# A change to a kernel

A Trainium2 kernel in raw Bass. Each change is traced through the code before it is run; then its result is given, and at the end why.

## The inputs

From the reference program:

~~~python
D_MODEL = 1024
BATCH = 1
SEQ = 512
DEPTH = 1
DEC_BATCH = 8
DEC_SEQ = 4
PAST_LEN = 4096
PAGE_SIZE = 128
HEAD_DIM = 64
MIX_WIDTH = D_MODEL
ML_WIDTH = D_MODEL // 4
ML_HEADS = ML_WIDTH // HEAD_DIM
ML_CHUNK = 64
LRU_WIDTH = D_MODEL // 4
LRU_BLOCKS = LRU_WIDTH // HEAD_DIM
LRU_C = 8.0
CONV_W = 4
NSA_WIDTH = MIX_WIDTH - ML_WIDTH - LRU_WIDTH
NSA_HEADS = NSA_WIDTH // HEAD_DIM
NSA_KV_HEADS = 2
NSA_REP = NSA_HEADS // NSA_KV_HEADS
NSA_KV_WIDTH = NSA_KV_HEADS * HEAD_DIM
CMP_BLK = 32
CMP_HID = 2 * HEAD_DIM
SLC_BLK = 64
N_SEL = 16
WINDOW = 512
WIN_QBLK = 128
SEL_QBLK = 128
FORCE_BONUS = 100.0
XA_HEADS = 4
XA_HEAD_DIM = 128
XA_INNER = XA_HEADS * XA_HEAD_DIM
N_MEM = 256
N_GROUPS = 4
EXP_PER_GROUP = 4
N_EXPERTS = N_GROUPS * EXP_PER_GROUP
EXP_FF = 256
TOP_FINE = 2
EPS = 1e-6
NEG = -1e30
IN_NAMES = ('ml_q', 'ml_k', 'ml_v', 'ml_o', 'ml_i', 'ml_f', 'lru_x', 'lru_g', 'nsa_q', 'k_cmp', 'v_cmp', 'k_slc', 'v_slc', 'k_win', 'v_win', 'nsa_gate')
~~~

The reference program's inputs, by name, type and shape:

~~~text
x_prompt: float32 [1, 512, 1024]
x_sample: float32 [8, 4, 1024]
cache_nsa_kv: float32 [1, 320, 128, 4, 2, 64]
state_nsa_win: float32 [1, 8, 512, 2, 2, 64]
state_mlstm_C: float32 [1, 8, 4, 64, 64]
state_mlstm_n: float32 [1, 8, 4, 64]
state_mlstm_m: float32 [1, 8, 4]
state_rglru_h: float32 [1, 8, 256]
state_rglru_conv: float32 [1, 8, 3, 256]
cache_mem_kv: float32 [1, 8, 256, 2, 4, 128]
page_table: int32 [8, 32]
mem_prompt: float32 [1, 256, 1024]
norm_mix: float32 [1, 1024]
w_in: float32 [1, 1024, 2848]
ml_i_bias: float32 [1, 4]
ml_f_bias: float32 [1, 4]
conv_w: float32 [1, 4, 256]
conv_b: float32 [1, 256]
lru_wa: float32 [1, 4, 64, 64]
lru_ba: float32 [1, 256]
lru_wx: float32 [1, 4, 64, 64]
lru_bx: float32 [1, 256]
lru_lambda: float32 [1, 256]
phi_w1: float32 [1, 2, 2048, 128]
phi_b1: float32 [1, 2, 128]
phi_w2: float32 [1, 2, 128, 64]
cmp_pos: float32 [1, 2, 32, 64]
mix_norm: float32 [1, 1024]
w_out: float32 [1, 1024, 1024]
norm_xa: float32 [1, 1024]
norm_mem: float32 [1, 1024]
xa_wq: float32 [1, 1024, 512]
xa_wkv: float32 [1, 1024, 1024]
xa_wo: float32 [1, 512, 1024]
norm_ffn: float32 [1, 1024]
router_gw: float32 [1, 1024, 4]
router_gb: float32 [1, 4]
router_ew: float32 [1, 1024, 16]
router_eb: float32 [1, 16]
exp_w_gate: float32 [1, 16, 1024, 256]
exp_w_up: float32 [1, 16, 1024, 256]
exp_w_down: float32 [1, 16, 256, 1024]
final_norm: float32 [1024]
~~~

## The kernel

This version passes the check below. Parts that the changes do not touch are left out, as marked.

~~~python
from contextlib import ExitStack
import numpy as np
import concourse.bass as bass
from concourse import mybir
F32 = mybir.dt.float32
I32 = mybir.dt.int32
F32R = mybir.dt.float32r
ALU = mybir.AluOpType
ACT = mybir.ActivationFunctionType
AX = mybir.AxisListType.X
P = 128
D = 1024
KT = D // P
TP = 512
NB, ST = 8, 4
TS = NB * ST
NT = TP + TS
QT = TP // P
HD = 64
MLH = 4
G, REP = 2, 4
PAGE, PAST = 128, 4096
NPB = PAST // PAGE
CT = PAST // 256
NCB = PAST // 32
PCB = TP // 32
WIN = 512
XH, XD, NM = 4, 128, 256
NE, FF = 16, 256
NOV = (2 * NT) // (P + 1)
NSL = NE + NOV
# ... lines 32 to 34 left out
RING = 4
# ... lines 36 to 116 left out
    def __init__(self, eng, sem, base=0):
        self.eng, self.sem, self.base, self.n = eng, sem, base, 0
# ... lines 119 to 134 left out
def build(nc, I, O, K):
    with ExitStack() as ctx:
        sem = Semaphores(nc)
        def sb(name, shape, dt=F32):
            return ctx.enter_context(nc.sbuf_tensor(name, shape, dt))
# ... lines 140 to 145 left out
        ring = sb("ring", [P, RING, KT, P])
        yT = sb("yT", [P, KT, NT])
        memtok = sb("memtok", [P, 2, 2 * XH * XD])
        def const(name, rows=P):
# ... lines 150 to 152 left out
        w_loaded = [sem(f"w_loaded{u}") for u in range(RING)]
# ... lines 154 to 231 left out
        def norm_act(act, k, x, out, width=NT, after=None):
# ... lines 233 to 242 left out
            act.activation(stdt[:, 0:w], sums[0][:, 0:w], ACT.Sqrt, bias=const("eps"),
                           scale=1.0 / D).then_inc(std_ready, 1)
# ... lines 245 to 288 left out
        out_dma = sem("out_dma")
        stores = [0]
        def store(eng, dst, src, scattered=False):
            stores[0] += 16
            return eng.dma_start(dst, src, allow_slow_non_contiguous=scattered).then_inc(out_dma, 16)
# ... lines 294 to 299 left out
        x_flat = xT[:, :, :].rearrange("p k n -> p (k n)")
        x_dram = nc.dram_tensor("x_dram", (P, KT * NT), F32).ap()
        rows_dram = nc.dram_tensor("rows_dram", (NSL * P, D), F32).ap()
        zero_ready, zeroed = sem("zero_ready"), sem("zeroed")
# ... lines 304 to 307 left out
        TK, TV, TOKKV = 0, 2, 4
        TGATE = 10
        with ExitStack() as c1:
# ... lines 311 to 321 left out
            with block:
                @block.sync
                def _(sp):
# ... lines 325 to 335 left out
                    for n in range(NPT):
# ... lines 337 to 350 left out
                        for dst, m, src in cols:
                            sp.dma_start(ring[:, u, :, dst:dst + m], w[:, :, src:src + m]).then_inc(w_loaded[u], 16)
                    sp.wait_ge(turned_out, 10)
                    sp.dma_start(x_dram, x_flat).then_inc(x_saved, 16)
                    w = I["xa_wkv"][0].rearrange("(k p) n -> p k n", p=P)
                    for n in range(8):
                        slot_free(sp, "mem", n // RING, n % RING)
                        sp.dma_start(ring[:, n % RING, :, :], w[:, :, P * n:P * n + P]).then_inc(w_loaded[n % RING], 16)
                    sp.wait_ge(x_saved, 16)
                @block.gpsimd
                def _(pool):
                    for n, s_ in enumerate(w_done + w_split + out_taken):
                        pool.memset(spare[0:1, n:n + 1], 0.0).then_inc(s_, RING // 2)
                    rows = [(V_MIX, I["norm_mix"][0]), (V_XA, I["norm_xa"][0]), (V_MEM, I["norm_mem"][0]),
                            (V_FFN, I["norm_ffn"][0]), (V_FIN, I["final_norm"]), (V_CB, I["conv_b"][0]),
                            (V_BA, I["lru_ba"][0]), (V_BX, I["lru_bx"][0]), (V_LAM, I["lru_lambda"][0]),
                            (V_Y, I["mix_norm"][0, 0:512])]
                    for at, v in rows:
                        n = v.shape[0] // P
                        pool.dma_start(vecs[at:at + n, :], v.rearrange("(k p) -> k p", p=P)).then_inc(vecs_here, 16)
                    for g in range(G):
                        pool.dma_start(vecs[V_Y + 4:V_Y + 8, 64 * g:64 * g + 64],
                                       I["mix_norm"][0, 512 + 256 * g:768 + 256 * g]
                                       .rearrange("(r d) -> r d", r=REP)).then_inc(vecs_here, 16)
                    pool.dma_start(vecs[V_CW:V_CW + 8, :], I["conv_w"][0].rearrange("j (k p) -> (j k) p", p=P))\
                        .then_inc(vecs_here, 16)
                    pool.dma_start(vecs[V_PB:V_PB + 2, :], I["phi_b1"][0]).then_inc(vecs_here, 16)
# ... lines 378 to 401 left out
                def _(act):
                    act.wait_ge(rest_here, 16)
                    act.wait_ge(turned_out, 15)
                    norm_act(act, 0, xT, hT)
                    norm_act(act, 1, mT, hmT, NM)
                    with act.Fori(0, NPT // RING) as it:
                        for u in (0, 2):
                            output_here(act, "in", it, u)
                            act_copy(act, pT[:, bass.ds(it * RING + u, 1), :].rearrange("p a n -> p (a n)"), 0)\
                                .then_inc(out_taken[0], 1)
                    for n in range(0, 8, 2):
                        output_here(act, "mem", n // RING, n % RING)
                        act_copy(act, memkv[:, n, :], 0, NM).then_inc(out_taken[0], 1)
                @block.vector
                def _(dve):
# ... lines 417 to 432 left out
                    def take_in(it, n):
                        if n % 2:
                            output_here(dve, "in", it, n)
                            dve_copy(dve, pT[:, bass.ds(it * RING + n, 1), :].rearrange("p a n -> p (a n)"), 1)\
                                .then_inc(out_taken[1], 1)
                    split_and_take(dve, NPT // RING, split_in, take_in)
                    def split_mem(it, u):
                        split_weights(dve, "mem", it, u, wparts)
                    def take_mem(it, n):
                        if n % 2:
                            output_here(dve, "mem", it, n)
                            dve_copy(dve, memkv[:, bass.ds(it * RING + n, 1), :].rearrange("p a n -> p (a n)"), 1, NM)\
# ... lines 445 to 447 left out
        tok = mixed.enter_context(nc.sbuf_tensor("tok", [P, QT, 11, P], F32))
        toks = mixed.enter_context(nc.sbuf_tensor("toks", [TS, 11, P], F32))
        gate_p = mixed.enter_context(nc.sbuf_tensor("gate_p", [P, QT, 24], F32))
        gate_s = mixed.enter_context(nc.sbuf_tensor("gate_s", [TS, 24], F32))
        lru_state = mixed.enter_context(nc.sbuf_tensor("lru_state", [32, 256], F32))
        lruT = mixed.enter_context(nc.sbuf_tensor("lruT", [P, 2, 32], F32))
        state_here, tok_turned = sem("state_here"), sem("tok_turned")
        tok_copied = [sem("tok_copied_act"), sem("tok_copied_dve")]
        to_turn = [T_K, T_K + 1, T_V, T_V + 1, T_KC, T_VC, T_KS, T_VS, T_KW, T_VW, T_GT]
        groups = []
        for q in range(QT + 1):
            at, rows = (P * q, P) if q < QT else (TP, TS)
            for j in range(0, len(to_turn), 4):
                part = to_turn[j:j + 4]
                dst = tok[:, q, j:j + len(part), :] if q < QT else toks[:, j:j + len(part), :]
                groups.append(([pT[:, t, at:at + rows] for t in part], rows, dst))
        for q in range(2):
# ... lines 465 to 500 stand in the diff
                    if n >= 4:
                        pe.wait_ge(tok_copied[n % 2], n // 2 - 1)
                    for i, src in enumerate(srcs):
                        mm = pe.transpose(work[n % 4][0:rows, P * i:P * i + P], src, ident)
                    mm.then_inc(tok_turned, 1)
                pe.wait_ge(state_here, 32)
                pe.wait_ge(tok_copied[0], len(groups) // 2 + len(groups) % 2 - 1)
                pe.wait_ge(tok_copied[1], len(groups) // 2)
                n = len(groups)
                for k in range(2):
                    mm = pe.transpose(work[n % 4][:, 32 * k:32 * k + 32], lru_state[:, P * k:P * k + P],
                                      ident[0:32, 0:32])
                mm.then_inc(tok_turned, 1)
            def copy_out(eng, par):
                for n, (srcs, rows, dst) in enumerate(groups):
                    if n % 2 == par:
# ... lines 517 to 519 left out
                        ins.then_inc(tok_copied[par], 1)
            @block.scalar
            def _(act):
                copy_out(act, 0)
                act.wait_ge(tok_copied[0], 8)
                act.wait_ge(tok_copied[1], 7)
                act.activation(gate_p[:, :, :], tok[:, :, TGATE, 0:24], ACT.Sigmoid)
                act.activation(gate_s[:, :], toks[:, TGATE, 0:24], ACT.Sigmoid)
            @block.vector
            def _(dve):
                copy_out(dve, 1)
                dve.wait_ge(tok_turned, len(groups) + 1)
                dve.tensor_copy(lruT[:, :, :],
                                work[len(groups) % 4][:, 0:64].rearrange("p (k c) -> p k c", k=2))
        with ExitStack() as c3:
            def t3(name, shape):
                return c3.enter_context(nc.sbuf_tensor(name, shape, F32))
            XP = TP + 3
# ... lines 538 to 544 stand in the diff
            hseq = t3("hseq", [P, 2, NT])
            lam = t3("lam", [P, 8, 2])
            hl = t3("hl", [P, 2, 9])
# ... lines 548 to 554 stand in the diff
            lam_in = sem("lam_in")
# ... lines 556 to 566 stand in the diff
                        store(sp, O["h_p"][0, :, cols], hlT[0:1, k, :])
# ... lines 568 to 581 stand in the diff
                    pe.wait_ge(conv_done, 1)
                    n = 0
                    for k in range(2):
                        for j in range(2):
                            if n >= 2:
                                pe.wait_ge(gates_done, n - 1)
                            pe.matmul(gemm_big[n % 2][:, :], wab[:, j, k, :], xc[:, k, 0:TP], start=True, stop=True)
                            pe.matmul(gemm_small[n % 2][:, 0:TS], wab[:, j, k, :], xc[:, k, TP:NT],
                                      start=True, stop=True).then_inc(lru_mm, 1)
# ... lines 591 to 598 left out
                def _(act):
# ... lines 600 to 602 left out
                    for k in range(2):
                        for j, (dst, bias) in enumerate(((gr, V_BA), (gi, V_BX))):
                            act.wait_ge(lru_mm, n + 1)
# ... lines 606 to 622 left out
                def _(dve):
# ... lines 624 to 675 left out
                    for k in range(2):
                        def step(x, t):
                            return x[:, k, TP:NT].rearrange("p (b t) -> p b t", t=ST)[:, :, t]
                        for t in range(ST):
# ... lines 680 to 683 left out
                    for k in range(2):
                        c.step(dve.tensor_copy(hl[:, k, 1:9],
                                               h[:, k, TP:NT].rearrange("p (b t) -> p b t", t=ST)[:, :, ST - 1]))
                        c.step(dve.tensor_copy(cl[:, k, 3:27].rearrange("p (b j) -> p b j", b=NB),
                                               xsam[:, k, :, ST:ST + 3]))
# ... lines 689 to 691 left out
                    dve.wait_ge(last_turned, 1)
                    dve.tensor_copy(hlT[:, :, :], work[0][0:9, 0:256].rearrange("p (k c) -> p k c", k=2))\
                        .then_inc(last_out, 1)
                    dve.tensor_copy(clT[:, :, :], work[1][0:27, 0:256].rearrange("p (k c) -> p k c", k=2))\
# ... lines 696 to 709 stand in the diff
            sg = t4("sg", [P, 2, NT])
# ... lines 711 to 722 stand in the diff
            vw = idle[:, 4 * TP:4 * TP + QT * MLH * (HD + 1)].rearrange("p (q h d) -> p q h d", q=QT, h=MLH)
            KM = idle[0:TS, 0:2 * TP].rearrange("p (j b d) -> p j b d", j=2, b=NB)
            dgs, Es, Ws = (t4(n, [TS, MLH, TS]) for n in ("dgs", "Es", "Ws"))
            vws = t4("vws", [TS, MLH, HD + 1])
            em = t4("em", [P, NT])
# ... lines 728 to 734 stand in the diff
                sem(f"ml_{n}") for n in ("mb", "dg", "e", "s", "w", "pv"))
            fin_mm, em_out, y_done = sem("ml_fin_mm"), sem("ml_em_out"), sem("ml_y")
            vw_ready, km_ready, cn_mm, cn_out, cp_mm, cp_out = (
                sem(f"ml_{n}") for n in ("vw", "km", "cn_mm", "cn_out", "cp_mm", "cp_out"))
            cn_scaled = sem("ml_cn_scaled")
            samp_mm, samp_e, samp_w, qw_ready = (sem(f"ml_{n}") for n in ("samp_mm", "samp_e", "samp_w", "qw"))
            steps = [(h, kt) for h in range(MLH) for kt in range(QT)]
# ... lines 742 to 762 stand in the diff
                            sp.dma_start(raw[:, j, :, a, :],
                                         O["kv_p"][0, 0, 256 * j + a:256 * j + 256:2, 0:2].rearrange(
                                             "p c g d -> p (c g) d")).then_inc(raw_here, 16)
# ... lines 766 to 771 stand in the diff
                        for br in range(3):
                            sp.dma_start(gq[ST * h:ST * h + ST, :, br],
                                         gate_dram.rearrange("(b t) c -> c t b", b=NB)[8 * br + h],
# ... lines 775 to 781 stand in the diff
                    sp.wait_ge(cp_out, 1)
                    store(sp, O["C_p"][0, 0].rearrange("h e d -> e h d"), Cp[0:HD, :, :])
                    store(sp, O["n_p"][0, 0:1], Cp[HD:HD + 1, :, :])
                    for h in range(MLH):
# ... lines 786 to 792 stand in the diff
                    for h in range(MLH):
                        if h >= 2:
                            pe.wait_ge(c0_out, h - 1)
                        for b in range(NB):
                            mm = pe.transpose(work[h % 2][0:HD, HD * b:HD * b + HD], Cn[0:HD, h, b, :],
                                              ident[0:HD, 0:HD])
                        mm.then_inc(c0_mm, 1)
                    for h in range(MLH):
                        mm = pe.transpose(work[2][0:HD, NB * h:NB * h + NB], n0[:, HD * h:HD * h + HD],
                                          ident[0:NB, 0:NB])
                    mm.then_inc(c0_mm, 1)
                    pe.wait_ge(rows_ready, 2)
                    for q in range(QT + 1):
                        at, n = (P * q, P) if q < QT else (TP, TS)
                        for j, row in enumerate((av, wrow)):
# ... lines 808 to 892 left out
                def _(act):
                    one = const("ones")[:, 0:1]
                    act.activation(sg[:, :, :], pT[:, T_O:T_O + 2, :], ACT.Sigmoid)
                    act.wait_ge(ml_chain, 2)
                    act.activation(lf[:, :], ax[:, :], ACT.Exp, scale=-1.0).then_inc(ml_act, 1)
                    act.wait_ge(ml_act, 1)
                    act.activation(lf[:, :], lf[:, :], ACT.Ln, bias=one[0:MLH]).then_inc(ml_act, 1)
                    act.wait_ge(ml_in, 16 * 12)
# ... lines 901 to 907 left out
                    act.wait_ge(rows_ready, 1)
# ... lines 909 to 911 left out
                    act.activation(decay[:, :], decay[:, :], ACT.Exp).then_inc(rows_ready, 1)
# ... lines 913 to 944 left out
                def _(dve):
# ... lines 946 to 948 left out
                    dve.wait_ge(ml_in, 16 * 12)
# ... lines 950 to 953 left out
                    dve.wait_ge(ml_act, 2)
# ... lines 955 to 976 left out
                    dve.tensor_copy(mend[:, 1:9], steps_of(emrow)[:, :, ST - 1]).then_inc(rows_ready, 1)
# ... lines 978 to 1042 left out
                    def spread_keys(h):
                        k, o = h // 2, HD * (h % 2)
                        dve.tensor_tensor(KM[:, h % 2, :, :],
                                          toks[:, TK + k, o:o + HD].unsqueeze(1).to_broadcast([TS, NB, HD]),
# ... lines 1047 to 1051 left out
                    for h in range(MLH):
# ... lines 1053 to 1055 left out
                        dve.scalar_tensor_tensor(out=Cn[:, h, :, :],
                                                 in0=work[1 + h % 2][0:HD + 1, :].rearrange("p (b d) -> p b d", b=NB),
                                                 scalar=HD ** -0.5, in1=Cn[:, h, :, :], op0=ALU.mult, op1=ALU.add)\
                            .then_inc(cn_out, 1)
                    dve.wait_ge(cp_mm, 1)
                    dve.tensor_scalar(Cp[:, :, :], work[3][0:HD + 1, 0:256].rearrange("p (h d) -> p h d", h=MLH),
# ... lines 1062 to 1066 left out
            return mm
        def hidden(pe, w1, ZT, nblk, dst):
            for kv in range(2):
                for c in range(16):
# ... lines 1071 to 1090 stand in the diff
        tab_here, pg_here = sem("tab_here"), sem("pages_here")
        pages = stdt[0:1, 0:NB * NPB].bitcast(I32)
# ... lines 1093 to 1127 stand in the diff
                            mm = pe.matmul(work[3][:, NCOL * kv:NCOL * kv + NCOL], w1[kv][:, c, :], ZT[:, kv, c, :],
                                           start=(c == 0), stop=(c == 15))
                    mm.then_inc(h_mm, 1)
                    pe.wait_ge(h_ready, 1)
                    for g in range(G):
                        mm = pe.matmul(work[1][:, 0:PCB], w2[:, g, :], hid[:, 0, g, :], start=(g == 0), stop=(g == 1))
                    mm.then_inc(kv_mm, 1)
                    pe.wait_ge(hrep_ready, 1)
                    for g in range(G):
                        mm = pe.matmul(work[2][HD * g:HD * g + HD, 0:HD], hrep[:, g, :, :].rearrange("p r n -> p (r n)"),
                                       w2[:, 2, 0:HD], start=True, stop=True)
                    mm.then_inc(kv_mm, 1)
                @block.scalar
                def _(act):
                    act.wait_ge(h_mm, 1)
                    act.wait_ge(hb_ready, 1)
                    for kv in range(2):
                        ins = act.activation(hid[:, kv, :, :].rearrange("p g n -> p (g n)"),
                                             work[3][:, NCOL * kv:NCOL * kv + 2 * PCB], ACT.Gelu_apprx_tanh,
                                             bias=hb[:, kv:kv + 1])
                    ins.then_inc(h_ready, 1)
                @block.vector
                def _(dve):
                    for j in range(2):
                        dve.wait_ge(z_mm, j + 1)
                        for kv in range(2):
                            for g in range(G):
                                at = PCB * g + 8 * j
                                ins = dve.tensor_copy(
                                    ZT[:, kv, :, at:at + 8],
                                    work[j][:, P * (2 * kv + g):P * (2 * kv + g) + P].rearrange("p (n c) -> p c n", c=16))
# ... lines 1159 to 1166 left out
                    for g in range(G):
                        rows = slice(HD * g, HD * g + HD)
                        for r in range(REP):
                            at = 16 * g + ST * r
                            dve.tensor_copy(QB[rows, :, at:at + ST],
# ... lines 1172 to 1174 left out
                    dve.tensor_copy(vnew[:, 0, :], toks[:, TOKKV + 3, :])
                    dve.tensor_copy(vnew[:, 1, :], toks[:, TOKKV + 5, :])
# ... lines 1177 to 1191 left out
        with ExitStack() as c6:
            def t6(name, shape):
                return c6.enter_context(nc.sbuf_tensor(name, shape, F32))
            qz = ring[:, :, :, :].rearrange("p u k c -> p (u k c)").rearrange("p (g r t) -> p g r t", g=G, r=REP)
            qz_zero, qz_ready = sem("qz_zero"), sem("qz_ready")
# ... lines 1197 to 1202 stand in the diff
            cs_mm, nchain, c_exp, pc_mm, pc_out = (
                sem(f"nsa_{n}") for n in ("cs_mm", "chain", "c_exp", "pc_mm", "pc_out"))
            s_mm, s_max, p_exp, d_ready, pt_mm, pt_out, pv_mm, y_out, pc_ready = (
                sem(f"nsa_{n}") for n in ("s_mm", "s_max", "p_exp", "d", "pt_mm", "pt_out", "pv", "y", "pc"))
            steps6 = [(r, br, qt, g) for r in range(REP) for br in range(2) for qt in range(QT) for g in range(G)]
            PER_R = 2 * QT * G
            with nc.Block() as block:
                @block.sync
                def _(sp):
                    load_phi_rows(sp, x_flat[:, 0:32 * P].rearrange("p (t h) -> p t h", h=P), 0, w1k_here)
                @block.gpsimd
# ... lines 1214 to 1219 stand in the diff
                    pe.wait_ge(qz_ready, 1)
                    for qt in range(QT):
                        for r in range(REP):
                            for g in range(G):
                                at = PCB * (REP * qt + r)
                                mm = pe.matmul(work[g][:, at:at + PCB],
                                               qz[:, g, r, P * qt:P * qt + P], kcp[:, :], start=True, stop=True)
# ... lines 1227 to 1234 left out
                    def scores(n):
# ... lines 1236 to 1238 left out
                        pe.matmul(work[n % 4][:, 0:P * qt + P], qz[:, g, r, P * qt:P * qt + P],
                                  pT[:, (T_KS, T_KW)[br], 0:P * qt + P],
                                  start=True, stop=True).then_inc(s_mm, 1)
                    def values(n):
# ... lines 1243 to 1250 left out
                        for kt in range(qt + 1):
                            mm = pe.matmul(y[HD * g:HD * g + HD, P * qt:P * qt + P],
                                           tok[:, kt, TOKKV + 3 + 2 * br, HD * g:HD * g + HD],
# ... lines 1254 to 1353 left out
        with ExitStack() as c7:
            def t7(name, shape, dt=F32):
                return c7.enter_context(nc.sbuf_tensor(name, shape, dt))
            R = 32
            w1 = (x_flat[:, 0:32 * P].rearrange("p (t h) -> p t h", h=P), t7("w1v", [P, 32, P]))
            w2 = t7("w2s", [P, 3, P])
# ... lines 1360 to 1364 left out
            kv = t7("kv", [P, CT, 2, 2, P])
# ... lines 1366 to 1394 left out
            m_ready, e_ready, pt_mm, pt_out, pt2_out, o_mm, o_ready, ot_mm, chain7 = (
                sem(f"s_{n}") for n in ("m", "e", "pt_mm", "pt_out", "pt2_out", "o_mm", "o", "ot_mm", "chain"))
# ... lines 1397 to 1401 left out
            def settled_pe(pe, n=0, sem_=None, bank_=gemm_big[0]):
                ins = pe.transpose(bank_[:, 0:P], ident, ident)
                if n:
                    ins.then_inc(sem_, n)
# ... lines 1406 to 1418 left out
            def load_raw(eng, kind, here, b, tiles, turned, scored=None, page=None):
# ... lines 1420 to 1422 left out
                for j in tiles:
# ... lines 1424 to 1426 left out
                    for half in range(2):
                        page_half(eng, raw_slot(j), page[2 * (j % 8) + half], half, slice(0, 2)).then_inc(here(j), 16)
# ... lines 1429 to 1456 left out
            with nc.Block() as block:
                @block.sync
                def _(sp):
                    sp.wait_ge(pg_here, 16)
                    def load_kv(b):
# ... lines 1462 to 1465 left out
                        for j in range(CT):
                            sp.wait_ge(o_mm, b * NO + (2 + j // 4))
                            for half in range(2):
                                page_half(sp, kv[:, j, :, :, :], page[2 * j + half], half, slice(2, 4)).then_inc(kv_here[j // 2], 16)
# ... lines 1470 to 1476 left out
                    sp.dma_start(x_flat, x_dram).then_inc(x_back, 16)
                    sp.wait_ge(x_back, 16)
                @block.gpsimd
                def _(pool):
                    pool.memset(w2[:, :, :], 0.0).then_inc(s_w2z, 1)
                    pool.wait_ge(pg_here, 16)
                    load_raw(pool, POOL, lambda j: rawc_here[j], 0, early, None)
                    load_raw(pool, POOL, lambda j: rawc_here[j], 1, early, 0)
                    load_raw(pool, POOL, lambda j: rawc_here[j], 1, late, 0)
                    with pool.Fori(0, NB - 2) as b:
                        page = [page_numbers(POOL, b + 2, CT // 2 * i) for i in range(2)]
                        load_raw(pool, POOL, lambda j: rawc_here[j], b + 2, early, b * CT + CT, b * 3 + 2, page[0])
                        load_raw(pool, POOL, lambda j: rawc_here[j], b + 2, late, b * CT + CT, None, page[1])
# ... lines 1490 to 1881 left out
        with ExitStack() as c8:
# ... lines 1883 to 1897 left out
            with nc.Block() as block:
                @block.sync
                def _(sp):
                    sp.dma_start(heads[:, :], K["heads"]).then_inc(heads_here, 16)
                    w = I["w_out"][0]
                    for n in range(8):
                        u, cols_ = n % RING, slice(P * n, P * n + P)
                        if n == RING - 1:
                            sp.wait_ge(zeroed, 16 * NSL)
# ... lines 1907 to 1914 left out
                    for n in range(4):
                        slot_free(sp, "xq", 0, n)
                        sp.dma_start(ring[:, n, :, :], w[:, :, P * n:P * n + P]).then_inc(w_loaded[n], 16)
# ... lines 1918 to 1939 left out
                def _(act):
                    for k in range(KT):
                        act.activation(nT[:, k, :], yT[:, k, :], ACT.Square).then_inc(hsq, 1)
                    act.wait_ge(hss, 1)
                    for i in range(2):
                        ins = act.activation(hstd[:, HALF * i:HALF * i + HALF], work[i][0:16, 0:HALF], ACT.Sqrt,
                                             bias=const("eps", 16), scale=1.0 / HD)
                    ins.then_inc(hsd, 1)
                    norm_act(act, 2, xT, yT, after="out")
                    for n in (0, 2):
                        output_here(act, "xq", 0, n)
                        act_copy(act, qx[:, n, :], 0).then_inc(out_taken[0], 1)
# ... lines 1952 to 1990 left out
            with ExitStack() as c9:
                def t9(name, shape):
                    return c9.enter_context(nc.sbuf_tensor(name, shape, F32))
# ... lines 1994 to 2019 left out
                with nc.Block() as block:
                    @block.sync
                    def _(sp):
                        mem = I["cache_mem_kv"][0].rearrange("b (c p) v h d -> b p c v (h d)", p=P)
                        for b in range(KX):
                            sp.dma_start(kx[:, b, :, :], mem[b, :, :, 0, :]).then_inc(kx_here[b], 16)
                        for b in range(NB):
                            sp.dma_start(vx(b, slice(0, 2), slice(0, 512)), mem[b, :, :, 1, :]).then_inc(vx_here, 16)
                        for b in range(KX, NB):
                            sp.wait_ge(sk_mm, 2 * (b - KX + 1))
                            sp.dma_start(kx[:, b % KX, :, :], mem[b, :, :, 0, :]).then_inc(kx_here[b % KX], 16)
                    @block.gpsimd
                    def _(pool):
                        pool.memset(qm[:, :], 0.0).then_inc(qm_zero, 1)
# ... lines 2034 to 2214 left out
            with nc.Block() as block:
                @block.sync
                def _(sp):
                    w = I["xa_wo"][0].rearrange("(k p) n -> p k n", p=P)
                    for n in range(8):
                        slot_free(sp, "xo", n // RING, n % RING)
                        sp.dma_start(ring[:, n % RING, 0:XH, :], w[:, :, P * n:P * n + P]).then_inc(w_loaded[n % RING], 16)
                    sp.dma_start(rw_[:, :, 0:4], I["router_gw"][0].rearrange("(k p) n -> p k n", p=P))\
                        .then_inc(r_here, 16)
                    sp.dma_start(rw_[:, :, 4:NR], I["router_ew"][0].rearrange("(k p) n -> p k n", p=P))\
                        .then_inc(r_here, 16)
                    sp.dma_start(rb[:, 0:4], I["router_gb"].to_broadcast([P, 4])).then_inc(r_here, 16)
                    sp.dma_start(rb[:, 4:NR], I["router_eb"].to_broadcast([P, NE])).then_inc(r_here, 16)
                    for j in range(3):
                        load_gate_up(sp, j, slots[j])
                        load_down(sp, j, slots[j])
                @block.tensor
                def _(pe):
                    pe_gemm(pe, "xo", 8, XH, lambda k: [x[:, k, :] for x in nparts], wparts, 4 * KT)
                    norm_pe(pe, 3, yT)
                    pe.wait_ge(rw_split, 1)
                    pe.wait_ge(std_ready, 4)
                    for k in range(KT):
                        pe.wait_ge(x_split, 4 * KT + XH + k + 1)
                        mm = product(pe, [(work[i][0:NR, 0:HALF], HALF * i) for i in range(2)],
                                     [x[:, k, :] for x in rparts], [x[:, k, :] for x in nparts], k == 0, k == KT - 1)
                    mm.then_inc(lt_mm, 1)
                @block.scalar
                def _(act):
                    norm_act(act, 3, xT, yT, after="xo")
                @block.vector
                def _(dve):
                    def split_xo(it, u):
                        split_weights(dve, "xo", it, u, wparts, XH)
                    split_x(dve, ox, nparts, range(XH))
                    split_first(split_xo)
                    def take_xo(it, n):
                        output_here(dve, "xo", it, n)
                        dve_add(dve, tile_of(xT, it, n), n % 2).then_inc(out_taken[n % 2], 1)
                    split_and_take(dve, 2, split_xo, take_xo)
                    dve.wait_ge(r_here, 64)
                    split(dve, rw_[:, :, :], rparts[0][:, :, :], rparts[1][:, :, :], rw_high, 1).then_inc(rw_split, 1)
                    norm_split(dve, 3, xT, V_FFN, yT, nparts)
                    dve.wait_ge(lt_mm, 1)
                    dve.tensor_copy(lgT[:, 0:HALF], work[0][0:NR, 0:HALF])
                    dve.tensor_copy(lgT[:, HALF:NT], work[1][0:NR, 0:HALF]).then_inc(lt_out, 1)
        with ExitStack() as c11:
            def t11(name, shape, dt=F32):
                return c11.enter_context(nc.sbuf_tensor(name, shape, dt))
# ... lines 2264 to 2291 left out
            l_mm, chain11, r_exp, r_sub = (sem(f"r_{n}") for n in ("l_mm", "chain", "exp", "sub"))
# ... lines 2293 to 2295 left out
            xs_here = [sem(f"xs_here{j}") for j in range(RING)]
# ... lines 2297 to 2301 left out
            f_sum, f_sq, f_std, f_out, f_chain, f_stored = (
                sem(f"f_{n}") for n in ("sum", "sq", "std", "out", "chain", "stored"))
# ... lines 2304 to 2306 left out
            with nc.Block() as block:
                @block.sync
                def _(sp):
# ... lines 2310 to 2334 left out
                    sp.wait_ge(out_dma, stores[0])
                @block.gpsimd
                def _(pool):
                    pool.wait_ge(zeroed, 16 * NSL)
# ... lines 2339 to 2346 left out
                    def load_rows(n):
                        if n >= RING:
                            pool.wait_ge(xt_mm, n - RING + 1)
                        pool.indirect_dma_start(
                            xs[:, n % RING, :], None, rows_dram[:, :],
                            bass.IndirectOffsetOnAxis(ap=slot_row[:, slots[n]:slots[n] + 1], axis=0),
                            bounds_check=NSL * P - 1, oob_is_err=False).then_inc(xs_here[n % RING], 16)
# ... lines 2354 to 2366 left out
                    for j in range(2):
                        pool.wait_ge(y_here[j], 16 * (NSL // 2))
# ... lines 2369 to 2375 left out
                def _(pe):
# ... lines 2377 to 2409 left out
                    def turn_slot(n):
                        pe.wait_ge(xs_here[n % RING], 16 * (n // RING + 1))
# ... lines 2412 to 2462 left out
                def _(act):
# ... lines 2464 to 2497 left out
                    for q in range(NQ):
# ... lines 2499 to 2503 left out
                        act.activation(fin[0:rows, 1, q:q + 1], fin[0:rows, 0, q:q + 1], ACT.Sqrt,
                                       bias=const("eps", rows), scale=1.0 / D).then_inc(f_std, 1)
                @block.vector
                def _(dve):
# ... lines 2508 to 2615 left out
                    def take_y(n):
# ... lines 2617 to 2619 left out
                        dve.tensor_copy(ysl[:, n % 2, 512:D], gemm_small[1][:, :]).then_inc(y_dve, 1)
# ... lines 2621 to 2682 left out
    for name, shape in _OUTS:
# ... lines 2684 to 2687 left out
~~~

## The check

Each version is built for the chip and then run in the instruction-level simulator with its race detector on. The run must end, and the outputs must be finite and agree with the reference within bounds. A version can fail by a data race, a semaphore race, a deadlock, NaN or inf, wrong values, a read of memory that it has not written, or a refusal by the build. The simulator fills memory that was never written with NaN and refuses most reads of bytes that still belong to an earlier tile.

## Change 1, to the kernel above

~~~diff
--- before.py
+++ after.py
@@ -465,36 +465,34 @@
             for j in range(0, 8, 4):
                 groups.append(([memkv[:, j + i, P * q:P * q + P] for i in range(4)], P,
                                memtok[:, q, P * j:P * j + 512].rearrange("p (k c) -> p k c", k=4)))
+        state = ctx.enter_context(ExitStack())
+        def s4(name, shape):
+            return state.enter_context(nc.sbuf_tensor(name, shape, F32))
+        wab = s4("wab", [P, 2, 2, P])
+        mlb, m0, n0 = s4("mlb", [MLH, 2]), s4("m0", [MLH, NB]), s4("n0", [NB, 256])
+        Cn = s4("Cn", [HD + 1, MLH, NB, HD])
+        Cp, mend = s4("Cp", [HD + 1, MLH, HD]), s4("mend", [MLH, 9])
+        w_zero, w_here, ml_in = sem("lru_zero"), sem("lru_w"), sem("ml_in")
         with nc.Block() as block:
             @block.sync
             def _(sp):
                 sp.dma_start(lru_state[0:24, :], I["state_rglru_conv"][0].rearrange("b j w -> (b j) w"))\
                     .then_inc(state_here, 16)
                 sp.dma_start(lru_state[24:32, :], I["state_rglru_h"][0]).then_inc(state_here, 16)
-                store(sp, O["win_s"][0, :, 0:WIN - ST].rearrange("b t c g d -> b (t c g d)"),
-                      I["state_nsa_win"][0, :, ST:WIN].rearrange("b t c g d -> b (t c g d)"))
-                n = 0
-                for q in range(QT + 1):
-                    n += 3
-                    sp.wait_ge(tok_copied[0], (n + 1) // 2)
-                    sp.wait_ge(tok_copied[1], n // 2)
-                    if q < QT:
-                        rows = slice(P * q, P * q + P)
-                        store(sp, O["kv_p"][0, 0, rows].rearrange("t c g d -> t (c g d)"),
-                              tok[:, q, TOKKV:TOKKV + 4, :].rearrange("p c n -> p (c n)"))
-                        store(sp, O["win_p"][0, 0, rows].rearrange("t c g d -> t (c g d)"),
-                              tok[:, q, TOKKV + 4:TOKKV + 6, :].rearrange("p c n -> p (c n)"))
-                    else:
-                        store(sp, O["kv_s"][0].rearrange("b t c g d -> (b t) (c g d)"),
-                              toks[:, TOKKV:TOKKV + 4, :].rearrange("p c n -> p (c n)"))
-                        for b in range(NB):
-                            store(sp, O["win_s"][0, b, WIN - ST:WIN].rearrange("t c g d -> t (c g d)"),
-                                  toks[ST * b:ST * b + ST, TOKKV + 4:TOKKV + 6, :].rearrange("p c n -> p (c n)"))
-                for q in range(2):
-                    n += 2
-                    sp.wait_ge(tok_copied[0], (n + 1) // 2)
-                    sp.wait_ge(tok_copied[1], n // 2)
-                    store(sp, O["mem_p"][0, 0, P * q:P * q + P].rearrange("t c h d -> t (c h d)"), memtok[:, q, :])
+                sp.wait_ge(w_zero, 1)
+                for j, name in enumerate(("lru_wa", "lru_wx")):
+                    for k in range(4):
+                        o = 64 * (k % 2)
+                        sp.dma_start(wab[o:o + 64, j, k // 2, o:o + 64], I[name][0, k]).then_inc(w_here, 16)
+                sp.dma_start(mlb[:, 0:1], I["ml_i_bias"].rearrange("a h -> h a"),
+                             allow_slow_non_contiguous=True).then_inc(ml_in, 16)
+                sp.dma_start(mlb[:, 1:2], I["ml_f_bias"].rearrange("a h -> h a"),
+                             allow_slow_non_contiguous=True).then_inc(ml_in, 16)
+                sp.dma_start(m0[:, :], I["state_mlstm_m"][0].rearrange("b h -> h b"),
+                             allow_slow_non_contiguous=True).then_inc(ml_in, 16)
+            @block.gpsimd
+            def _(pool):
+                pool.memset(wab[:, :, :, :], 0.0).then_inc(w_zero, 1)
             @block.tensor
             def _(pe):
                 for n, (srcs, rows, _) in enumerate(groups):
@@ -538,7 +536,6 @@
             xpad = t3("xpad", [P, 2, XP])
             xsam = t3("xsam", [P, 2, NB, ST + 3])
             xc = t3("xc", [P, 2, NT])
-            wab = t3("wab", [P, 2, 2, P])
             gr = t3("gr", [P, 2, NT])
             gi = t3("gi", [P, 2, NT])
             th = t3("th", [P, 2, NT])
@@ -548,7 +545,7 @@
             cl = t3("cl", [P, 2, 27])
             hlT = t3("hlT", [9, 2, P])
             clT = t3("clT", [27, 2, P])
-            w_zero, w_here, chain, lru_mm = sem("lru_zero"), sem("lru_w"), sem("lru_chain"), sem("lru_mm")
+            chain, lru_mm = sem("lru_chain"), sem("lru_mm")
             conv_done, gates_done, sp_done = sem("conv_done"), sem("gates_done"), sem("softplus_done")
             lru_act, last_done, last_turned, last_out = (
                 sem("lru_act"), sem("lru_last"), sem("lru_turned"), sem("lru_last_out"))
@@ -556,11 +553,26 @@
             with nc.Block() as block:
                 @block.sync
                 def _(sp):
-                    sp.wait_ge(w_zero, 1)
-                    for j, name in enumerate(("lru_wa", "lru_wx")):
-                        for k in range(4):
-                            o = 64 * (k % 2)
-                            sp.dma_start(wab[o:o + 64, j, k // 2, o:o + 64], I[name][0, k]).then_inc(w_here, 16)
+                    sp.dma_start(n0[:, :], I["state_mlstm_n"][0].rearrange("b h d -> b (h d)")).then_inc(ml_in, 16)
+                    for h in range(MLH):
+                        sp.dma_start(Cn[0:HD, h, :, :], I["state_mlstm_C"][0, :, h].rearrange("b e d -> e b d"))\
+                            .then_inc(ml_in, 16)
+                        sp.dma_start(Cn[HD:HD + 1, h, :, :], I["state_mlstm_n"][0:1, :, h, :]).then_inc(ml_in, 16)
+                    for q in range(QT):
+                        rows = slice(P * q, P * q + P)
+                        store(sp, O["kv_p"][0, 0, rows].rearrange("t c g d -> t (c g d)"),
+                              tok[:, q, TOKKV:TOKKV + 4, :].rearrange("p c n -> p (c n)"))
+                        store(sp, O["win_p"][0, 0, rows].rearrange("t c g d -> t (c g d)"),
+                              tok[:, q, TOKKV + 4:TOKKV + 6, :].rearrange("p c n -> p (c n)"))
+                    store(sp, O["kv_s"][0].rearrange("b t c g d -> (b t) (c g d)"),
+                          toks[:, TOKKV:TOKKV + 4, :].rearrange("p c n -> p (c n)"))
+                    for b in range(NB):
+                        store(sp, O["win_s"][0, b, WIN - ST:WIN].rearrange("t c g d -> t (c g d)"),
+                              toks[ST * b:ST * b + ST, TOKKV + 4:TOKKV + 6, :].rearrange("p c n -> p (c n)"))
+                    for q in range(2):
+                        store(sp, O["mem_p"][0, 0, P * q:P * q + P].rearrange("t c h d -> t (c h d)"), memtok[:, q, :])
+                    store(sp, O["win_s"][0, :, 0:WIN - ST].rearrange("b t c g d -> b (t c g d)"),
+                          I["state_nsa_win"][0, :, ST:WIN].rearrange("b t c g d -> b (t c g d)"))
                     sp.wait_ge(last_out, 2)
                     for k in range(2):
                         cols = slice(P * k, P * k + P)
@@ -568,14 +580,6 @@
                         store(sp, O["h_s"][0, :, cols], hlT[1:9, k, :])
                         store(sp, O["conv_p"][0, 0, :, cols], clT[0:3, k, :])
                         store(sp, O["conv_s"][0, :, :, cols].rearrange("b j w -> (b j) w"), clT[3:27, k, :])
-                @block.gpsimd
-                def _(pool):
-                    pool.memset(wab[:, :, :, :], 0.0).then_inc(w_zero, 1)
-                    pool.memset(ring[:, RING - 1, :, :], 0.0).then_inc(zero_ready, 1)
-                    pool.wait_ge(zero_ready, 1)
-                    for s in range(NSL):
-                        pool.dma_start(rows_dram[P * s:P * s + P, :], ring[:, RING - 1, :, :].rearrange("p k n -> p (k n)"))\
-                            .then_inc(zeroed, 16)
                 @block.tensor
                 def _(pe):
                     pe.wait_ge(w_here, 16 * 8)
@@ -696,14 +700,15 @@
                         .then_inc(last_out, 1)
         def load_phi1(sp, dst, kv, sem_):
             sp.dma_start(dst[:, :, :], I["phi_w1"][0, kv].rearrange("(c p) h -> p c h", p=P)).then_inc(sem_, 16)
+        def load_phi2(sp, w2, sem_):
+            sp.dma_start(w2[:, 0, 0:HD], I["phi_w2"][0, 0]).then_inc(sem_, 16)
+            sp.dma_start(w2[:, 1, HD:P], I["phi_w2"][0, 0]).then_inc(sem_, 16)
+            sp.dma_start(w2[:, 2, 0:HD], I["phi_w2"][0, 1]).then_inc(sem_, 16)
         with ExitStack() as c4:
             def t4(name, shape):
                 return c4.enter_context(nc.sbuf_tensor(name, shape, F32))
-            mlb = t4("mlb", [MLH, 2])
-            m0 = t4("m0", [MLH, NB])
             lf, bsum, av, mx, wrow, emrow = (
                 t4(n, [MLH, NT]) for n in ("lf", "bsum", "av", "mx", "wrow", "emrow"))
-            mend = t4("mend", [MLH, 9])
             wcrow = t4("wcrow", [MLH, TS])
             decay = t4("decay", [MLH, NB])
             cols = t4("cols", [P, QT + 1, 2, MLH])
@@ -711,12 +716,9 @@
             wcb = t4("wcb", [P, 2, TS])
             qw = t4("qw", [HD, MLH, TS])
             nq = t4("nq", [HD, MLH, TS])
-            n0 = t4("n0", [NB, 256])
             n0T = t4("n0T", [HD, MLH, NB])
-            Cn = t4("Cn", [HD + 1, MLH, NB, HD])
             C0T = t4("C0T", [HD, MLH, NB, HD])
-            Cp = t4("Cp", [HD + 1, MLH, HD])
-            dg = t4("dg", [P, QT, P])
+            dg = wab[:, :, :, :].rearrange("p j k n -> p (j k) n")
             idle = ring[:, :, :, :].rearrange("p u k c -> p (u k c)")
             E = idle[:, 0:2 * TP].rearrange("p (j t) -> p j t", j=2)
             W = idle[:, 2 * TP:4 * TP].rearrange("p (j t) -> p j t", j=2)
@@ -728,7 +730,7 @@
             dd = stdt
             ax, ones4, fx = emrow, dd[0:MLH, :], em[0:MLH, :]
             db = t4("db", [HD + 1, MLH, NB])
-            ml_in, ml_chain, ml_act, rows_ready = sem("ml_in"), sem("ml_chain"), sem("ml_act"), sem("ml_rows")
+            ml_chain, ml_act, rows_ready = sem("ml_chain"), sem("ml_act"), sem("ml_rows")
             cols_mm, cols_out = sem("ml_cols_mm"), sem("ml_cols_out")
             c0_mm, c0_out = sem("c0_turned"), sem("c0_out")
             mb_ready, dg_ready, e_ready, s_ready, w_ready, pv_done = (
@@ -742,21 +744,13 @@
             raw = yT[:, 4:6, :].rearrange("p k n -> p (k n)")[:, 0:1024].rearrange("p (j k a d) -> p j k a d", j=2, k=4, a=2)
             pos = yT[0:32, 6, 0:P]
             phi1k = memkv[:, :, :].rearrange("p k n -> p (k n)").rearrange("p (c h) -> p c h", h=P)
-            raw_here, gate_dma, phi1_here = sem("rawp_here"), sem("gate_dma"), sem("phi1_here")
+            phi1v = x_flat[:, 0:16 * P].rearrange("p (c h) -> p c h", h=P)
+            phi2 = x_flat[:, 16 * P:19 * P].rearrange("p (c h) -> p c h", h=P)
+            raw_here, gate_dma, phi1_here, w2_zero = (
+                sem("rawp_here"), sem("gate_dma"), sem("phi1_here"), sem("w2_zero"))
             with nc.Block() as block:
                 @block.sync
                 def _(sp):
-                    sp.dma_start(mlb[:, 0:1], I["ml_i_bias"].rearrange("a h -> h a"),
-                                 allow_slow_non_contiguous=True).then_inc(ml_in, 16)
-                    sp.dma_start(mlb[:, 1:2], I["ml_f_bias"].rearrange("a h -> h a"),
-                                 allow_slow_non_contiguous=True).then_inc(ml_in, 16)
-                    sp.dma_start(m0[:, :], I["state_mlstm_m"][0].rearrange("b h -> h b"),
-                                 allow_slow_non_contiguous=True).then_inc(ml_in, 16)
-                    sp.dma_start(n0[:, :], I["state_mlstm_n"][0].rearrange("b h d -> b (h d)")).then_inc(ml_in, 16)
-                    for h in range(MLH):
-                        sp.dma_start(Cn[0:HD, h, :, :], I["state_mlstm_C"][0, :, h].rearrange("b e d -> e b d"))\
-                            .then_inc(ml_in, 16)
-                        sp.dma_start(Cn[HD:HD + 1, h, :, :], I["state_mlstm_n"][0:1, :, h, :]).then_inc(ml_in, 16)
                     sp.wait_ge(out_dma, stores[0])
                     for j in range(2):
                         for a in range(2):
@@ -766,6 +760,9 @@
                     sp.dma_start(pos[:, :], I["cmp_pos"][0].rearrange("v (c a) d -> (v c) (a d)", a=2))\
                         .then_inc(raw_here, 16)
                     load_phi1(sp, phi1k, 0, phi1_here)
+                    load_phi1(sp, phi1v, 1, phi1_here)
+                    sp.wait_ge(w2_zero, 1)
+                    load_phi2(sp, phi2, phi1_here)
                     sp.dma_start(gate_dram, gate_s[:, :]).then_inc(gate_dma, 16)
                     sp.wait_ge(gate_dma, 16)
                     for h in range(8):
@@ -775,7 +772,7 @@
                                          allow_slow_non_contiguous=True).then_inc(gate_dma, 16)
                     sp.wait_ge(gate_dma, 16 * 25)
                     sp.wait_ge(raw_here, 80)
-                    sp.wait_ge(phi1_here, 16)
+                    sp.wait_ge(phi1_here, 16 * 5)
                     sp.wait_ge(rows_ready, 1)
                     store(sp, O["m_p"][0].rearrange("a h -> h a"), mend[:, 0:1], True)
                     store(sp, O["m_s"][0].rearrange("b h -> h b"), mend[:, 1:9], True)
@@ -786,7 +783,9 @@
                         sp.wait_ge(cn_out, h + 1)
                         store(sp, O["C_s"][0, :, h].rearrange("b e d -> e b d"), Cn[0:HD, h, :, :])
                         store(sp, O["n_s"][0:1, :, h, :], Cn[HD:HD + 1, h, :, :])
-                    sp.wait_ge(out_dma, stores[0])
+                @block.gpsimd
+                def _(pool):
+                    pool.memset(phi2[:, :, :], 0.0).then_inc(w2_zero, 1)
                 @block.tensor
                 def _(pe):
                     pe.wait_ge(ml_in, 16 * 12)
@@ -1071,20 +1070,12 @@
                     mm = pe.matmul(dst[:, 2 * nblk * kv:2 * nblk * (kv + 1)], w1[kv][:, c, :],
                                    ZT[:, kv, c, :, :].rearrange("p g n -> p (g n)"), start=(c == 0), stop=(c == 15))
             return mm
-        def load_phi(sp, w1, w2, sem_):
-            for kv in range(2):
-                if w1[kv] is not None:
-                    load_phi1(sp, w1[kv], kv, sem_)
-            load_phi2(sp, w2, sem_)
         def load_phi_rows(sp, dst, kv, sem_):
             for g in range(G):
                 sp.dma_start(dst[HD * g:HD * g + HD, :, :], I["phi_w1"][0, kv].rearrange("(t d) h -> d t h", d=HD))\
                     .then_inc(sem_, 16)
         w1k_here = sem("w1k_here")
-        def load_phi2(sp, w2, sem_):
-            sp.dma_start(w2[:, 0, 0:HD], I["phi_w2"][0, 0]).then_inc(sem_, 16)
-            sp.dma_start(w2[:, 1, HD:P], I["phi_w2"][0, 0]).then_inc(sem_, 16)
-            sp.dma_start(w2[:, 2, 0:HD], I["phi_w2"][0, 1]).then_inc(sem_, 16)
+        state.close()
         kcp = mixed.enter_context(nc.sbuf_tensor("kcp", [P, PCB], F32))
         vexp = mixed.enter_context(nc.sbuf_tensor("vexp", [P, REP, G, HD], F32))
         tab = mixed.enter_context(nc.sbuf_tensor("tab", [P, 8, TP], F32))
@@ -1093,35 +1084,31 @@
         with ExitStack() as c5:
             def t5(name, shape):
                 return c5.enter_context(nc.sbuf_tensor(name, shape, F32))
-            w1 = (phi1k, t5("w1p", [P, 16, P]))
-            w2 = t5("w2p", [P, 3, P])
+            w1 = (phi1k, phi1v)
+            w2 = phi2
             NCOL = G * PCB + 1
             ZT = t5("ZTp", [P, 2, 16, NCOL])
             hid = t5("hid", [P, 2, G, PCB])
             hrep = t5("hrep", [P, G, REP, PCB])
             vrep = t5("vrep", [P, HD])
             qb_zero, scaled = sem("QB_zero"), sem("q_scaled")
-            phi_here, w2_zero = sem("phi_here"), sem("w2_zero")
             z_mm, z_out, hb_ready, h_mm, h_ready, hrep_ready, kv_mm, vrep_ready = (
                 sem(f"pcmp_{n}") for n in ("z_mm", "z_out", "hb", "h_mm", "h", "hrep", "kv_mm", "vrep"))
             with nc.Block() as block:
                 @block.sync
                 def _(sp):
-                    sp.wait_ge(w2_zero, 1)
-                    load_phi(sp, (None, w1[1]), w2, phi_here)
+                    sp.wait_ge(out_dma, stores[0])
                     sp.dma_start(tab[:, :, :], K["prompt"]).then_inc(tab_here, 16)
                     sp.dma_start(pages[:, :], I["page_table"].rearrange("b n -> (b n)").rearrange("(a n) -> a n", a=1))\
                         .then_inc(pg_here, 16)
                 @block.gpsimd
                 def _(pool):
                     pool.memset(QB[:, :, :], 0.0).then_inc(qb_zero, 1)
-                    pool.memset(w2[:, :, :], 0.0).then_inc(w2_zero, 1)
                 @block.tensor
                 def _(pe):
                     for j in range(2):
                         turn_cmp(pe, raw[:, j, :, :, :], work[j]).then_inc(z_mm, 1)
                     pe.transpose(work[2][:, 0:32], pos[:, :], ident[0:32, 0:32]).then_inc(z_mm, 1)
-                    pe.wait_ge(phi_here, 64)
                     pe.wait_ge(z_out, 3)
                     for kv in range(2):
                         for c in range(16):
@@ -1197,6 +1184,7 @@
             sc = t6("sc", [P, QT, G, REP, PCB])
             mxc, smc = t6("mxc", [P, QT * 8]), t6("smc", [P, QT * 8])
             pcT = t6("pcT", [P, TP])
+            zrow = t6("zrow", [P, D])
             Pb = t6("Pb", [P, 4, TP])
             PT = t6("PT", [P, 2, TP])
             stat = t6("stat", [P, 4, 4])
@@ -1214,6 +1202,11 @@
                 def _(pool):
                     pool.memset(qz[HD:P, 0, :, :], 0.0)
                     pool.memset(qz[0:HD, 1, :, :], 0.0).then_inc(qz_zero, 1)
+                    pool.memset(zrow[:, :], 0.0).then_inc(zero_ready, 1)
+                    pool.wait_ge(zero_ready, 1)
+                    for s in range(NSL):
+                        pool.dma_start(rows_dram[P * s:P * s + P, :], zrow[:, :]).then_inc(zeroed, 16)
+                    pool.wait_ge(zeroed, 16 * NSL)
                 @block.tensor
                 def _(pe):
                     pe.wait_ge(qz_zero, 1)
~~~

### Trace

1. Hunks in order.
   - Block after c1: a `state` stack with `wab, mlb, m0, n0, Cn, Cp, mend`. The token stores leave. Loads of `wab`, `mlb`, `m0` and the `wab` memset enter.
   - c3: `wab` and `w_zero, w_here` leave. `n0`/`Cn` loads and all token stores enter. Zeroing of `rows_dram` leaves.
   - `load_phi2` moves up.
   - c4: seven tensors leave; `dg` becomes a view of `wab`; `phi1v`, `phi2` are views of `x_flat`; the final `out_dma` wait leaves; a Pool memset enters.
   - Before c5: `load_phi` goes and `state.close()` comes.
   - c5: `w1p`, `w2p`, `phi_here` leave; SP first waits on `out_dma`.
   - c6: `zrow`, zeroing, and a wait on `zeroed`.

2. `wab`. Pool runs `memset(wab).then_inc(w_zero, 1)`, SP has `wait_ge(w_zero, 1)`, then 2 x 4 = 8 DMAs on `w_here`. PE in c3 has `pe.wait_ge(w_here, 16 * 8)` before the first matmul, so 128 is reached only when all have landed. The blocks `[o:o+64, j, k//2, o:o+64]` do not overlap.

3. `ml_in`. Two `mlb` loads and one `m0` give 48; `n0` plus 4 x 2 `Cn` loads give 144; the sum is 192 = 16 * 12. PE, ACT and DVE wait on the full 192 in c4. No partial wait is printed.

4. Token stores in c3. The removed waits on `tok_copied[0]` and `[1]` guarded SP inside the block where ACT and DVE filled `tok`, `toks`, `memtok`. Did those copies finish? ACT itself waits 8 and 7. PE waits for work reuse, if `groups` is 15 + 4 = 19: 9 + 1 - 1 = 9 and 9. The engine copies run ahead of the block's end, and the next block starts on all engines after it. No printed line of c3 or c4 writes `tok` or `memtok`. The `win_s` pieces are rows 0..507 and 508..511, disjoint.

5. Readback. c4's SP keeps `sp.wait_ge(out_dma, stores[0])` ahead of the read of `O["kv_p"]` and ahead of `load_phi1(sp, phi1k, 0, ...)` over `memkv`. The count is taken while building, after all c3 stores, so it includes the moved ones.

6. `hlT` and `clT` at the end of c3. Eight stores read them after `last_out`, and c3 closes with no completion wait. Bytes above the state area: 4120 + 448 + 4352 + 3 x 4352 + 4352 + 64 + 72 + 216 = 26680, so `hlT` is near 26680 to 27704 and `clT` to 28728. In c4: 13056 + 128 + 32 + 160 + 4352 + 256 + 512 + 512 + 128 = 19136, so `C0T` is near 19136 to 27328, then `dgs, Es, Ws` to 28864. The overlap is real. Formerly the `ml_in` DMAs were issued by SP after these stores and PE waited on them; now they come before. That gave no guarantee either: the Trainium skill's DMA page ("DMA: Bandwidth & Descriptors") says completion is not FIFO per issuing engine.

7. How soon can the overwrite come? The tail of `C0T` is h = 3: PE has `pe.wait_ge(c0_out, h - 1)`, so two copies must precede the fourth set of transposes, and the last copy follows that. `dgs` comes later still. The stores are eight tiny ones, issued before SP reaches the block's end. The 4 MB `win_s` copy stands before them, but SP issues it at c3's start, well ahead of the scan work that precedes `last_out`. The writer of `C0T` is left out. The window is narrow and remains the open risk.

8. Another access in the old text: 24 Pool DMAs read `ring[:, RING - 1]`, elements 3072 on, with no `wait_ge` on `zeroed` in c3, while `vw` covers 2048 to 3088 of the same ring. The new version takes that source away: it reads `zrow`.

9. `dg`. `"p j k n -> p (j k) n"` of [P, 2, 2, P] is [P, 4, P], equal to the old [P, QT, P]. PE's c3 reads of `wab` lie in the block before, so the view is free.

10. `phi1v` is `x_flat` 0 to 2048, `phi2` is 2048 to 2432. `x_flat` has 8 x 544 = 4352 elements, and `x_saved` was waited for in c1's block. `memset(phi2)` increments `w2_zero`, and SP waits before `load_phi2`. The loads are 2 + 3 = 5, matching `wait_ge(phi1_here, 16 * 5)`. c5's PE loses `wait_ge(phi_here, 64)`, which that SP wait replaces. c6 overwrites `x_flat` only in the next block. No printed line in c4 uses `xT`; `QB`'s place is left out.

11. `state.close()` with stores of `Cn`, `Cp`, `mend` possibly in flight. State bytes: 2048 + 8 + 32 + 1024 + 8192 + 1024 + 36 = 12364, with `Cn` from about 3112. New tensors: `kcp` 64, `vexp` 2048 (ends at 2112), `tab` 16384 (ends at 18496). Only `tab` covers the store sources, and its DMA follows `sp.wait_ge(out_dma, stores[0])` in c5, which counts c4's stores. `ZT` starts above 12364, where nothing is being stored. `vexp` touches only `wab`, `mlb`, `m0`, `n0`. The order of opening and closing is nested.

12. Space. c3 is about 28.7 KB plus 12.4 KB of state. c4 holds the same state plus about 32 KB, its old size with `dg` gone and `wab` in. c5 loses 8192 + 1536. c6 gains 4096, but its full total cannot be formed.

13. Zeroing in c6. The memset gives `zero_ready` 1, then 24 DMAs from `zrow`, then `pool.wait_ge(zeroed, 16 * NSL)` = 384 before `zrow` is freed. The same 384 serves the later waits. `load_phi` has no printed caller left; hidden ones are unseen.

14. Weighing. Counts, shapes and the early close of `state` hold. The riskiest new access, `tab` over `Cn`, is closed by c5's `out_dma` wait. The `hlT`/`clT` reuse in c4 has no explicit completion wait and could be reported as a data race, yet the stores are short and the overwriting copies come behind several steps. The forecast is a pass, with a data race as the chief alternative.

Verdict before the run: it passes the check (chance of passing: 62 in 100).

### Result

The version failed with a data race.

~~~text
RaceCondition: Single-core race (core 0)
WRITE(C0T) without proper synchronization with prior op READ(hlT) that updates out_dma to 336, but this WRITE only waited on out_dma >= 0. The prior op is SDMA packets on HWDGE queue of SP (qSPDynamicHW) engines 0 (#108 on engine 0).
Prior Instruction I-1286 :  SP DMACopy wait:S[lru_last_out]>=2 out=[dt.float32@out_h_p_set:[[128, 1], [1, 128]]] in=[dt.float32@hlT_set:[[256, 1], [1, 128]]] queue=qSPDynamicHW mode=Copy oob_is_err=True cce_op=AluOpType.bypass single_packet=False ant_dge_precooked=True  update:S[out_dma]+=16
Current Instruction I-1819 : ACT Activation wait:S[c0_turned]>=4 out=[dt.float32@C0T_set+1536:[[2048, 64], [1, 512]]] in=[dt.float32@bank5_set:[[512, 64], [1, 512]], 0, 1, 0] func=ActivationFunctionType.Copy  update:S[c0_out]++1
~~~

## Trying a fix

Steps 6 and 7 found it: I-1286, the `h_p` store whose end brings `out_dma` to 336, reads `hlT` while I-1819 writes `C0T` with `out_dma >= 0`. The moved `ml_in` loads exposed it; `hlT` and `clT` must outlive c4, without making c4's engines wait for every store.

~~~diff
--- before.py
+++ after.py
@@ -473,4 +473,5 @@
         Cn = s4("Cn", [HD + 1, MLH, NB, HD])
         Cp, mend = s4("Cp", [HD + 1, MLH, HD]), s4("mend", [MLH, 9])
+        hlT, clT = s4("hlT", [9, 2, P]), s4("clT", [27, 2, P])
         w_zero, w_here, ml_in = sem("lru_zero"), sem("lru_w"), sem("ml_in")
         with nc.Block() as block:
@@ -544,6 +545,4 @@
             hl = t3("hl", [P, 2, 9])
             cl = t3("cl", [P, 2, 27])
-            hlT = t3("hlT", [9, 2, P])
-            clT = t3("clT", [27, 2, P])
             chain, lru_mm = sem("lru_chain"), sem("lru_mm")
             conv_done, gates_done, sp_done = sem("conv_done"), sem("gates_done"), sem("softplus_done")
~~~

The last c3 stores now read bytes that no c4 tensor shares. After `state.close()`, `hlT` and `clT` end near 14412 bytes, inside `tab`, which ends at 18496 and is loaded after c5's `out_dma` wait; `ZT` lies above. Left-out lines could hide a second race or a space limit, but the printed orders hold, so a pass is likely. Chance of passing: 85 in 100.

The patched version failed with a data race.

~~~text
RaceCondition: Serialization hazard (Pool instruction with Q7 core 0 writing SBUF partitions 64-79 then Pool instruction with Q7 core 4 writing SBUF partitions 64-79): the earlier instruction is Pool instruction #28 and engine Pool is only synchronized with Pool instructions through #27 when the current instruction issues; two Q7 cores both reading, or both writing, the same 16 SBUF partitions at the same time can corrupt data and hang the Pool engine (seen on trn2 hardware). Make the Pool engine wait for the earlier instruction's completion before it issues the current one.
Earlier instruction:
I-2271 :  PL Memset out=[dt.float32@ring_set+262144:[[4096, 64], [1, 2048]]] mode=Const constant=0 
Current instruction:
I-2273 :  PL Memset out=[dt.float32@zrow_set:[[1024, 128], [1, 1024]]] mode=Const constant=0  update:S[zero_ready]++1
~~~

### A second try, on top of the first

The first fault is gone: no `hlT` race is reported, and another that it hid now shows. In c6, I-2271 (#28) is `pool.memset(qz[HD:P, 0, :, :], 0.0)`. Its operand starts at partition 64, so core 0 writes 64-79. I-2273, `pool.memset(zrow[:, :], 0.0)`, starts at partition 0, so core 4 writes 64-79. Pool is synchronized only through #27, and no wait stands between them. Change 1 set this off by adding the `zrow` memset after the two `qz` memsets. A repair must put a Pool completion wait between the `zrow` memset and #28. Moving that memset and its existing wait on `zero_ready` in front supplies one with no new semaphore or count. The other memsets the change adds, of `wab` and `phi2`, share no block with another Pool compute instruction.

~~~diff
--- before.py
+++ after.py
@@ -1200,8 +1200,8 @@
                 @block.gpsimd
                 def _(pool):
+                    pool.memset(zrow[:, :], 0.0).then_inc(zero_ready, 1)
+                    pool.wait_ge(zero_ready, 1)
                     pool.memset(qz[HD:P, 0, :, :], 0.0)
                     pool.memset(qz[0:HD, 1, :, :], 0.0).then_inc(qz_zero, 1)
-                    pool.memset(zrow[:, :], 0.0).then_inc(zero_ready, 1)
-                    pool.wait_ge(zero_ready, 1)
                     for s in range(NSL):
                         pool.dma_start(rows_dram[P * s:P * s + P, :], zrow[:, :]).then_inc(zeroed, 16)
~~~

The `zrow` memset's own completion raises `zero_ready` to 1 before #28's successor in place, the `qz[HD:P]` memset, issues. The two `qz` memsets keep their order and touch different halves, as in the passing kernel. The 24 DMAs still follow the `zrow` wait, and 384 on `zeroed` is unchanged. No space is added. The remaining risk is a further fault in c6 or later, since the detector stops at the first one. Chance of passing: 85 in 100.

The patched version passed the check.

The run confirms that both reported races are gone; it was not run on a chip. The patch cures both: disjoint bytes for the first, a Pool wait for the second. It gives up overlap between the `zrow` and `qz` memsets, and 2048 bytes through c4. "must" is too strong in both tries: in the first, ACT could instead wait for the `hlT` store before it writes `C0T`, and in the second another engine could zero `zrow`. "#28's successor in place" is the former #28 itself. That c4 stays below c7's peak was a guess that rests on left-out lines.

## Why change 1 failed

Two rules decide. The Trainium skill's DMA page says that a later descriptor on one engine's queue completes only after an earlier one has finished reading. Before the change the `ml_in` loads were issued after the last c3 stores, so PE's full wait likely covered their source reads. Now the loads are issued before those stores, and no semaphore orders the store's read of `hlT` before ACT's write of `C0T`.

The skill's GPSIMD page says that each Q7 core starts its share of the next Pool instruction without waiting for the others. Cores are counted from the operand's start partition, so two Pool instructions need a completion wait between them when different cores would both read, or both write, the same 16 partitions. The `zrow` memset and the `qz` memset at partition 64 are such a pair; the two `qz` memsets also start apart but share no partitions. The old zeroing ran in c3, apart from `qz`.

On a chip a late DMA read could store `C0T` data into `h_p`; the ordering is truly missing, though how often it strikes is not run.

The trace in hindsight. Step 6 computed the right overlap but went wrong at "That gave no guarantee either". It applied the rule that completion is not FIFO per issuing engine, which concerns a later DMA that does not use all the engines of the earlier one. The danger here is a source still being read, and within one ring a later packet's write comes after an earlier packet's read. The store reported is on engine 0, and HWDGE takes the lowest-numbered engines, so the `ml_in` loads used engine 0 too.

Step 7 named the very tail, h = 3, then set elapsed time against a missing wait ("tiny", "narrow"). `c0_out` orders PE after ACT's earlier copies, never after SP's store. Step 14 repeated this and ranked the certain absence of an ordering below a pass. It also called `tab` over `Cn` the riskiest new access, although a wait guards it and none guards `C0T` over `hlT`.

The printed code shows it: the twelve `ml_in` increments all stand before `sp.wait_ge(last_out, 2)`, and no ACT or PE line in the trace's own chain waits on `out_dma`. `clT`, near 27704 to 28728, lies under `dgs`, `Es`, `Ws` (27328 to 28864) and is likely exposed in the same way, though not reported; the patched version moves it too.

Step 13 counted `zero_ready` and `zeroed` correctly but did not compare the start partitions of the new `zrow` memset and the `qz` memset at partition 64, which stand in one Pool block with no wait between them. The first race hid that fault.

To carry over. When loads are moved ahead of stores on one DMA queue, check whether a wait on those loads was what showed the stores' source reads finished before the source's space is reused. Where the byte ranges overlap and no semaphore path reaches the new writer, a short expected duration closes nothing. When a Pool instruction joins a block, compare its start partition with those of the Pool compute instructions around it that no wait separates from it, and see whether different cores would both read or both write the same 16 partitions.
